# A change to a kernel

A Trainium2 kernel in Tile. Each change is traced through the code before it is run; then its result is given, and at the end why.

## The inputs

From the reference program:

~~~python
D_MODEL = 1024
BATCH = 1
SEQ = 2048
DEPTH = 1
GRID_W = 64
MIX_WIDTH = 2 * D_MODEL
HG_WIDTH = MIX_WIDTH // 2
HG_HEAD_DIM = 128
HG_HEADS = HG_WIDTH // HG_HEAD_DIM
HG_CHUNK = 32
NA_WIDTH = MIX_WIDTH - HG_WIDTH
NA_HEAD_DIM = 64
NA_HEADS = NA_WIDTH // NA_HEAD_DIM
NA_ROWS_MAX = 8
NA_KC = 16
NA_SPAN = 2 * NA_KC
IN_COLS = 5 * HG_WIDTH + 4 * NA_WIDTH
ADA_COLS = 3 * D_MODEL
DEEPNORM_ALPHA = (2 * DEPTH) ** 0.25
DEEPNORM_BETA = (8 * DEPTH) ** -0.25
LN_EPS = 1e-5
RMS_EPS = 1e-6
kernel_name = "hymba_hgrn2_natten_deepnorm_encoder"
_drawn_inputs = setup_inputs
def setup_inputs(seed: int = 0) -> dict:
    key = jax.random.key(seed)
    ks = jax.random.split(key, 12)
    f32 = jnp.float32
    x = jax.random.normal(ks[0], (BATCH, SEQ, D_MODEL), f32)
    c = jax.random.normal(ks[1], (BATCH, D_MODEL), f32)
    ada_w = jax.random.normal(ks[2], (DEPTH, D_MODEL, ADA_COLS), f32) * D_MODEL ** -0.5
    ada_b = jax.random.normal(ks[3], (DEPTH, ADA_COLS), f32) * 0.02
    w_in = jax.random.normal(ks[4], (DEPTH, D_MODEL, IN_COLS), f32) * D_MODEL ** -0.5
    lb_logits = jax.random.normal(ks[5], (2, DEPTH, HG_WIDTH), f32)
    hg_norm_g = 1.0 + 0.02 * jax.random.normal(ks[6], (DEPTH, HG_HEAD_DIM), f32)
    rpb = jax.random.normal(ks[7], (DEPTH, NA_HEADS, 2 * NA_ROWS_MAX - 1, 2 * NA_KC - 1), f32) * 0.1
    w_out = jax.random.normal(ks[8], (DEPTH, MIX_WIDTH, D_MODEL), f32) * (MIX_WIDTH ** -0.5 * DEEPNORM_BETA)
    ln_g = 1.0 + 0.02 * jax.random.normal(ks[9], (DEPTH, D_MODEL), f32)
    ln_b = 0.02 * jax.random.normal(ks[10], (DEPTH, D_MODEL), f32)
    return {"x": x, "c": c, "ada_w": ada_w, "ada_b": ada_b, "w_in": w_in, "lb_logits": lb_logits,
            "hg_norm_g": hg_norm_g, "rpb": rpb, "w_out": w_out, "ln_g": ln_g, "ln_b": ln_b}
def setup_inputs(seed=0):
    import zlib
    import numpy as np
    out = dict(_drawn_inputs(seed))
    spreads = {}
    factors = {'ada_b': 4.584, 'hg_norm_g': 68.912, 'rpb': 62.222, 'ln_g': 22.032, 'ln_b': 23.242}
    for name, (base, spread) in spreads.items():
        noise = np.random.default_rng([zlib.crc32(name.encode()), seed]).standard_normal(out[name].shape)
        drawn = base * np.exp(spread * noise) if base else spread * noise
        out[name] = __import__('jax').numpy.asarray(drawn.astype(out[name].dtype))
    for name, factor in factors.items():
        out[name] = (out[name] * factor).astype(out[name].dtype)
    return out
~~~

## The kernel

This version passes the check below. Parts that the changes do not touch are left out, as marked.

~~~python
import math
from contextlib import ExitStack, contextmanager, nullcontext
from itertools import chain
import concourse.bass as bass
import concourse.tile as tile
from concourse import mybir
from concourse.masks import make_identity
from concourse._compat import with_exitstack
F32 = mybir.dt.float32
F32R = mybir.dt.float32r
U32 = mybir.dt.uint32
AF = mybir.ActivationFunctionType
ALU = mybir.AluOpType
PSUM = bass.MemoryType.PSUM
D = 1024
SEQ = 2048
P = 128
KT = D // P
HALF = 1024
GRP = 512
# ... lines 21 to 26 left out
LN_EPS = 1e-5
PRI = 1500
RMS_EPS = 1e-6
KS = (0, 8, 24, 32)
WR = 4
@with_exitstack
def body(ctx: ExitStack, tc: tile.TileContext, t):
    nc = tc.nc
    dve, act, pool, pe = nc.vector, nc.scalar, nc.gpsimd, nc.tensor
    dma = nc.sync.dma_start
    x, out = t["x"], t["out"]
    cp = ctx.enter_context(tc.tile_pool(name="cp", bufs=1))
    pp = ctx.enter_context(tc.tile_pool(name="pp", bufs=2, space=PSUM))
    main = ctx.enter_context(ExitStack())
    hp = main.enter_context(tc.tile_pool(name="hp", bufs=1))
    wp = main.enter_context(tc.tile_pool(name="wp", bufs=2))
    sh = main.enter_context(tc.tile_pool(name="sh", bufs=2))
    cur = {}
    @contextmanager
    def psum_phase(name, psb, pmap={}):
        with tc.tile_pool(name="p" + name, bufs=1, space=PSUM, reuse_waits="tile") as q:
            cur.update(psum=q, ps=psb, map=pmap)
            yield
    @contextmanager
    def phase(name, bufs, smap={}):
        with tc.tile_pool(name=name, bufs=1, reuse_waits="tile") as p:
            cur.update(pool=p, bufs=bufs, smap=smap)
            yield
    def dram(name, shape, dt=F32):
        if name in t:
            return t[name]
        return nc.dram_tensor(name, shape, dt, kind="Internal").ap()
# ... lines 59 to 61 left out
    c_d = dram("c_d", (D,))
# ... lines 63 to 68 left out
    nv_d = [dram(f"nv{i}", (SEQ, 256)) for i in range(4)]
# ... lines 70 to 78 left out
    def nm(s):
        cnt[0] += 1
        return f"{s}_{cnt[0]}"
    def tl(tag, dt=F32, shape=None):
        if tag in cur["smap"]:
            tag = cur["smap"][tag]
            return sh.tile([P, 512], dt, tag=tag, name=nm(tag), bufs=SH[tag])
        return cur["pool"].tile([P, 512] if shape is None else shape, dt, tag=tag, name=nm(tag), bufs=cur["bufs"].get(tag, 1))
    def short(dt=F32):
        return tl("s", dt)
    def ps(tag="mx"):
        if tag == "pj":
            return pp.tile([P, 512], F32, tag=tag, name=nm("pj"))
        tag = cur["map"].get(tag, tag)
        return cur["psum"].tile([P, 512], F32, tag=tag, name=nm("ps"), bufs=cur["ps"][tag])
    act.preload_act_table_set("natural_log_exp_and_others")
    ident = cp.tile([P, P], F32, name="ident")
    make_identity(nc, ident)
    ones = cp.tile([P, P], F32R, name="ones")
    pool.memset(ones.bitcast(F32), 1.0)
    eps_ln = cp.tile([P, 1], F32, name="eps_ln")
    pool.memset(eps_ln, LN_EPS)
# ... lines 101 to 136 stand in the diff
            mod["h"] = [short(), short()]
            for i in range(2):
                dma(mod["h"][i], c_d[i * 512:(i + 1) * 512].rearrange("(o n) -> o n", o=1).to_broadcast([P, 512]))
        mod[m] = [tl("x"), tl("x")]
        for i in range(2):
            dma(mod[m][i], t["ada_w"][16 + m][:, i * 512:(i + 1) * 512])
    def gate_sum(m):
        at = adab[:, 16 + m:17 + m]
        for i, dst in enumerate((gsum[:, m:m + 1], gatec[:, m:m + 1])):
            w = mod[m][i]
            pinned(dve.tensor_tensor_reduce(w, w, mod["h"][i], scale=1.0, scalar=at, op0=ALU.mult, op1=ALU.add, accum_out=dst))
            at = dst
        if m == KT - 1:
            dma(gate_d.rearrange("m p -> p m"), gatec)
    def rstd_of(dst, var):
        n = dst.shape[1]
        v = cp.tile([P, n], F32, tag=f"rs_v{n}", name=nm("v"), bufs=2)
        dve.tensor_scalar(v, var, 1.0, LN_EPS, op0=ALU.mult, op1=ALU.add)
        l = cp.tile([P, n], F32, tag=f"rs_l{n}", name=nm("l"), bufs=2)
        act.activation(l, v, AF.Ln)
        act.activation(dst, l, AF.Exp, scale=-0.5)
        dve.tensor_mul(l, dst, dst)
        dve.tensor_mul(l, l, v)
        dve.tensor_scalar(l, l, -0.5, 1.5, op0=ALU.mult, op1=ALU.add)
        dve.tensor_mul(dst, dst, l)
    def x_load(g, pre=None):
        xs = []
        for i in range(4):
            xt = [pre if pre and i == 0 else tl("x"), tl("x")]
            r0 = g * GRP + i * P
            for a in range(2):
                dma(xt[a], x[r0:r0 + P, a * 512:(a + 1) * 512])
            xs.append(xt)
        return xs
    def x_stats(xs, pin=lambda x: x):
        mv = cp.tile([P, 4, 2], F32, tag="xmv", name=nm("xmv"), bufs=2)
        for i in range(4):
            x_stat(xs[i], mv[:, i, :], pin)
        return x_rate(mv)
    def x_stat(xt, mv, pin=lambda x: x):
        st = cp.tile([P, 2, 6], F32, tag="bnst", name=nm("bnst"), bufs=4)
        for a in range(2):
            pin(dve.bn_stats(st[:, a, :], xt[a]))
        dve.bn_aggr(mv, st)
    def x_rate(mv):
        r = cp.tile([P, 4], F32, tag="xr", name=nm("xr"), bufs=2)
        rstd_of(r, mv[:, :, 1])
        b = cp.tile([P, 4], F32, tag="xb", name=nm("xb"), bufs=2)
        dve.scalar_tensor_tensor(b, mv[:, :, 0], -1.0, r, op0=ALU.mult, op1=ALU.mult)
        return mv, r, b
    def x_scale(xs, how, a, on_act=2):
        mv, r, b = how
        for i in range(4):
            if i < on_act:
                act.activation(xs[i][a], xs[i][a], AF.Identity, scale=r[:, i:i + 1], bias=b[:, i:i + 1])
            else:
                dve.tensor_scalar(xs[i][a], xs[i][a], mv[:, i, 0:1], r[:, i:i + 1], op0=ALU.subtract, op1=ALU.mult)
    def h_piece(xs, k, hi, lo, early=False):
        pt = ps("hx")
        for i in range(4):
            pe.transpose(pt[:, i * P:(i + 1) * P], xs[i][k // 4][:, (k % 4) * P:(k % 4 + 1) * P], ident)
        tmp = short()
        act.activation(tmp, pt, AF.Identity, scale=scale1[:, k:k + 1], bias=shift[:, k:k + 1])
        if early:
            act.activation(hi, tmp, AF.Copy)
            return lambda: dve.tensor_tensor(lo, tmp, hi, op=ALU.subtract)
        dve.tensor_copy(hi, tmp)
        dve.tensor_tensor(lo, tmp, hi, op=ALU.subtract)
    hts = {}
    def h_alloc():
        for g in range(2):
            for k in range(KT):
                for s in range(2):
                    hts[g, k, s] = hp.tile([P, GRP], F32R, tag=f"h{g}_{k}_{s}", name=nm("h"))
    def load_split(src, nb, alloc=None, pri=PRI, raws=None):
        his, los = [], []
        with tc.high_priority(offset=pri):
            for i in range(nb):
                raw = raws() if raws else wp.tile([P, 512], F32, tag="wraw", name=nm("wr"), bufs=WR)
                dma(raw, src(i))
                if alloc:
                    hi, lo = alloc("wh"), alloc("wl")
                else:
                    hi = wp.tile([P, 512], F32R, tag="whi", name=nm("wh"), bufs=4)
                    lo = wp.tile([P, 512], F32R, tag="wlo", name=nm("wl"), bufs=4)
                act.activation(hi, raw, AF.Copy)
                dve.tensor_tensor(lo, raw, hi, op=ALU.subtract)
                his.append(hi)
                los.append(lo)
        return his, los
    def proj_mm(pz, his, los, g, k):
        wh = his[k // 4][:, (k % 4) * P:(k % 4 + 1) * P]
# ... lines 229 to 237 stand in the diff
                for tp in range(2):
                    for i in range(2):
                        g, o = divmod(((t2 * 2 + tp) * 2 + i) * P, GRP)
                        hh, hl = (hts[g, k, s][:, o:o + P] for s in range(2))
                        for n, (a, b) in enumerate(((hh, wh), (hh, wl), (hl, wh))):
                            pe.matmul(pzs[tp][:, i * 256:(i + 1) * 256], a, b, start=(k == 0 and n == 0 and i == 0), stop=(k == KT - 1 and n == 2), skip_group_check=True)
                if k % 2:
                    if k == KT - 1:
                        for tp, pz in enumerate(pzs):
                            v = tl("vo")
                            with tc.high_priority(offset=PRI):
                                act.activation(v, pz, AF.Copy)
                                r0 = half * HALF + (t2 * 2 + tp) * 256
# ... lines 251 to 257 stand in the diff
    def lower_bounds():
        pinned(dve.tensor_tensor(lbt, lg, lg, op=ALU.subtract))
        act.activation(lbt, lbt, AF.Exp)
        dve.reciprocal(lg, lbt)
        dve.tensor_mul(lbt, lbt, lg)
        dve.tensor_tensor(lbt, lbt, lbt, op=ALU.subtract)
        dve.tensor_scalar(l1m, lbt, -1.0, 1.0, op0=ALU.mult, op1=ALU.add)
        act.activation(l1m, l1m, AF.Ln)
    normg = cp.tile([P, 1], F32, name="normg")
    sfb, pdb, pd_i, msk = [], [], [0], {}
    def hgrn_init():
        p = cur["pool"]
        msk["mskd"] = p.tile([P, 3, 32], F32, tag="mskd", name="mskd")
        dma(msk["mskd"], t["mskd"])
        for i in range(2):
            b = p.tile([P, 2 * P], F32, tag=f"pdb{i}", name=f"pdb{i}")
# ... lines 274 to 277 left out
    def sigmoid(e):
        dve.tensor_scalar_min(e, e, ECAP)
        act.activation(e, e, AF.Ln, bias=1.0)
        act.activation(e, e, AF.Exp, scale=-1.0)
    def rms_out(u, g, o_sb, sg, tok, lag=1):
        sq = tl("t")
        act.activation(sq, o_sb, AF.Square)
# ... lines 285 to 287 left out
        dve.tensor_tensor(sl_, sq, sh_, op=ALU.subtract)
        for _ in range(lag):
            yield
        pss = ps("ss")
        pe.matmul(pss, ones, sh_, start=True, stop=False)
        pe.matmul(pss, ones, sl_, start=False, stop=True)
        r = tl("t")
        act.activation(r, pss, AF.Ln, scale=1.0 / 128.0, bias=eps_rms)
        act.activation(r, r, AF.Exp, scale=-0.5)
        dve.tensor_mul(r, r, o_sb)
        yv = tl("t")
        dve.tensor_tensor(yv, r, sg, op=ALU.mult)
# ... lines 300 to 303 left out
    KUS = 0.68
    def hgrn_dense(u, half, bygroup=False, reload=None, feed=None):
        st = {"e": {}, "q": {}, "v": {}, "sg": {}}
        def out(n, g, pz):
# ... lines 308 to 322 left out
            else:
                with tc.high_priority(offset=PRI):
                    gt = tl("gt")
# ... lines 326 to 329 left out
                sg = tl("sg")
                dve.tensor_tensor(sg, gt, r, op=ALU.mult)
                st["sg"][g] = sg
        for gs in ((0,), (1,)) if bygroup else ((0, 1),):
            for n, c0 in HCOL:
                wv = t["w_in"][(c0 + u * P) // P]
                his, los = feed.take(2) if feed else load_split(lambda i: wv[:, i * 512:(i + 1) * 512], 2)
                for g in gs:
                    pz = ps("pj")
# ... lines 339 to 350 left out
    HTOT = 2 * len(HCOL) * KT * KUS
# ... lines 352 to 492 left out
            po = ps("po")
# ... lines 494 to 542 left out
        for _ in tail:
# ... lines 544 to 546 left out
    def hgrn_tail(u, half, sgs, ubs, decs, qibs, os_, decb_all):
        R = None
# ... lines 549 to 554 left out
        for g in (1, 0):
            po = os_[g]
            pend = []
            for b in range(3, -1, -1):
# ... lines 559 to 568 left out
                R = rn
# ... lines 570 to 593 left out
                po = ps("pc")
# ... lines 595 to 600 left out
        rows = tint.rearrange("a j q r h k -> (a j q) (r h k)").rearrange("(x y) m -> y x m", y=P)
        src = bigt.rearrange("p (o m) -> p o m", o=1).to_broadcast([P, 3, 448])
        pinned(dma(rows[:, :, 0:448], src))
        pinned(dma(rows[:, :, 960:1408], src))
    def bias_rows():
        rp = cp.tile([120, 62], F32, name="rp")
        for hh in range(2):
            src = t["rpb"][0, hh * 15, 0:1]
            pinned(dma(rp[:, hh * 31:hh * 31 + 31], bass.AP(src.tensor, src.offset, [[930, 8], [31, 15], [1, 31]])))
        return rp
    def bias_tables(rp):
        nbt = tl("nb", shape=[P, 3072])
        pool.memset(nbt, BIG)
        def put(j, i0, i1, kc0, dk, s0, ds):
            n = i1 - i0
            o = j * 1024 + i0 * 64 + kc0
            dst = bass.AP(nbt.tensor, nbt[:, o:o + 1].offset, [[nbt.ap[0][0], 120], [64 + dk, n], [32, 2], [1, 16]])
            src = bass.AP(rp.tensor, rp[:, s0:s0 + 1].offset, [list(rp.ap[0]), [ds, n], [31, 2], [1, 16]])
            pinned(dve.tensor_scalar(dst, src, 8.0, None, op0=ALU.mult))
        put(0, 0, 9, 0, 0, 15, -1)
        put(0, 9, 16, 1, 1, 7, 0)
        put(1, 0, 16, 0, 1, 7, 0)
        put(2, 0, 8, 8, 1, 7, 0)
        put(2, 8, 16, 16, 0, 7, -1)
        pinned(dma(nb_d, nbt[0:120]))
    def bias_pair(p):
        src = nb_d[p * 15:(p + 1) * 15].rearrange("r (q m) -> r q m", m=64)
# ... lines 628 to 649 left out
        src, to = nv_d[p2][half * HALF + KS[j], 0:1], nw_d[p2][j, half * (HALF // 2), 0:1]
        paced(dma(flat(to, to.offset, (32 * 256, 16), (1, 32 * 256)), flat(src, src.offset, (GW * 256, 16), (1, 32 * 256))))
    def expand():
        for _ in range(8):
# ... lines 654 to 681 left out
    NCOL = (("q", 5120), ("k", 6144), ("g", 8192))
    NCOL0 = (("k", 6144), ("q", 5120), ("g", 8192))
    def evac(pt):
        raw = tl("raw")
        with tc.high_priority(offset=PRI):
            act.activation(raw, pt, AF.Copy)
        return raw
    class Feed:
# ... lines 690 to 697 left out
                        raw = wp.tile([P, 512], F32, tag="wraw", name=nm("wr"), bufs=WR)
                        dma(raw, wv[:, i * 512:(i + 1) * 512])
                        self.raws[-1].append(raw)
        def split(self, n):
            self.load(n)
            while len(self.tiles) < min(n, len(self.cts)):
                self.tiles.append(([], []))
                for raw in self.raws[len(self.tiles) - 1]:
                    hi = wp.tile([P, 512], F32R, tag="whi", name=nm("wh"), bufs=4)
                    lo = wp.tile([P, 512], F32R, tag="wlo", name=nm("wl"), bufs=4)
                    tc.keep_in_program_order(act.activation(hi, raw, AF.Copy))
                    dve.tensor_tensor(lo, raw, hi, op=ALU.subtract)
                    for x, y in zip(self.tiles[-1], (hi, lo)):
                        x.append(y)
    class Chunks:
        def __init__(self, srcs):
            self.srcs, self.raws, self.tiles, self.taken, self.due = srcs, [], [], 0, []
            self.load(WR)
        def load(self, n):
            while len(self.raws) < min(n, len(self.srcs)):
                with tc.high_priority(offset=PRI):
                    raw = wp.tile([P, 512], F32, tag="wraw", name=nm("wr"), bufs=WR)
                    dma(raw, self.srcs[len(self.raws)])
                    self.raws.append(raw)
        def split(self):
            n = len(self.tiles)
            if n == len(self.srcs):
                return
            raw = self.raws[n]
            hi = wp.tile([P, 512], F32R, tag="whi", name=nm("wh"), bufs=4)
            lo = wp.tile([P, 512], F32R, tag="wlo", name=nm("wl"), bufs=4)
            pinned(act.activation(hi, raw, AF.Copy))
            dve.tensor_tensor(lo, raw, hi, op=ALU.subtract)
            self.tiles.append((hi, lo))
            self.load(n + 1 + WR)
        def free(self, lag=2):
            self.due.append(lag)
        def tick(self):
            self.due = [n - 1 for n in self.due]
            while self.due and self.due[0] <= 0:
                self.due.pop(0)
                self.split()
        def take(self, n):
            self.taken += n
            return Part(self, self.taken - n, 0), Part(self, self.taken - n, 1)
    class Part:
        def __init__(self, feed, at, s):
            self.feed, self.at, self.s = feed, at, s
# ... lines 746 to 752 stand in the diff
            r += [t["w_in"][c // P + u][:, i * 512:(i + 1) * 512] for _, c in NCOL0 for i in range(2)]
        return r + [t["w_in"][c // P][:, i * 512:(i + 1) * 512] for _, c in HCOL for i in range(2)]
    def first_stream(st, feed):
        if st.p % 2 == 0:
            for _ in vproj(t["w_v"][st.p // 2], nv_d[st.p // 2], 0, feed):
                feed.tick()
                yield 2.9
        todo = []
        for n, c in NCOL0:
            his, los = feed.take(2)
            for g in range(2):
                pz = ps("pj")
                for k in range(KT):
                    proj_mm(pz, his, los, g, k)
                    if k == KT - 1:
                        st.raws[n][g] = evac(pz)
                        todo = [(n, g)]
                    if g == 1 and k % 4 == 3:
                        feed.free()
                    feed.tick()
                    if k == 1 and todo:
                        st.piece(*todo.pop())
                    yield KUS
        st.piece(*todo.pop())
    def natten_stream(p, half, feed=None, bygroup=False):
        raws = {n: [None, None] for n, _ in NCOL}
        def gen():
            for gs in ((0,), (1,)) if bygroup else ((0, 1),):
                for n, c in NCOL:
                    if feed:
# ... lines 783 to 786 left out
                        his, los = feed.tiles[i]
                    else:
                        wv = t["w_in"][(c + p * P) // P]
                        his, los = load_split(lambda i: wv[:, i * 512:(i + 1) * 512], 2)
                    for g in gs:
                        pz = ps("pj")
# ... lines 793 to 800 left out
    NLEN = 2 * len(NCOL) * KT * KUS
    VLEN = 8 * 2.9
# ... lines 803 to 808 left out
    KBASE = (0, 4)
    KPIECE = (((0, 8, 0, 0), (8, 12, 1, 0)), ((0, 8, "k0", 0), (8, 12, "k1", 0), (12, 16, 0, 0), (16, 20, 0, 256), (20, 28, 1, 0)))
    keysets = []
    mirrors = []
    class Prep:
# ... lines 814 to 821 left out
        def src(self, n, R):
# ... lines 823 to 870 left out
        def piece(self, n, g):
            if n == "k":
                self.k(g)
                dma(nk_d[self.p][:, 256:768] if g else nk_d[self.p][:, 0:256], self.raws[n][g] if g else self.raws[n][g][:, 256:512])
            elif g:
                dma({"q": nq_d, "g": ng_d}[n][self.p], self.raws[n][g])
            elif n == "q":
                self.q(0)
            else:
                self.gate(0)
# ... lines 881 to 885 left out
    class Natten:
# ... lines 887 to 900 left out
                scs = [ps("sc"), ps("sc")]
# ... lines 902 to 941 left out
        def turned(self, R, ss):
            nch = (TILE[R][1] * 32 + P - 1) // P
            pts = []
            for hh, s in enumerate(ss):
                ptp = ps("pt")
                for c in range(nch):
                    pe.transpose(ptp[:, c * P:(c + 1) * P], s[:, c * P:(c + 1) * P], ident)
                pt = tl("pt")
# ... lines 950 to 958 left out
                self.po[R] = ps("po")
# ... lines 960 to 986 left out
    def natten_woven(st, nxt, pipe, extra=None, finish=False):
# ... lines 988 to 996 left out
        if st.half == 0:
            for i in (0, 2):
# ... lines 999 to 1005 left out
                yield 2
                tasks(i + 1)
            if finish:
                sums(pipe, 0)
                yield 1
            return
        for i in range(0, len(n.order), 2):
            R, js = n.order[i][0], [j for _, j in n.order[i:i + 2]]
            soft = n.scores(R, js)
            pipe.append([n, R, js[0], soft[0]()])
            sums(pipe, 3)
            yield 1
            turn(pipe, 3)
            pipe.append([n, R, js[1], soft[1]()])
            yield 2
            tasks(i)
            turn(pipe, 3)
            yield 1
            tasks(i + 1)
    def turn(pipe, n):
        if len(pipe) >= n:
            m, r, c, ss = pipe[-n]
            pipe[-n][3] = m.turned(r, ss)
    def sums(pipe, keep):
        while len(pipe) > keep:
            m, r, c, pts = pipe.pop(0)
            m.sums(r, c, pts)
    SH = {"e": 8, "q": 4, "vt": 4, "gt": 2, "sg": 4, "bk": 4}
    HPS = ({"tr": 1, "pu": 1, "pa": 1, "pb": 1, "po": 2}, {"ss": "po", "pc": "po"})
    SPS = ({"sc": 2, "pt": 2, "po": 2}, {"hx": "pt"})
# ... lines 1036 to 1133 stand in the diff
                st.piece(n, g)
        for _ in range(2):
            feed.free(0)
# ... lines 1137 to 1143 stand in the diff
        pipe, xs = [], {}
        def rows(g):
            xs[g] = x_load(2 + g)
        how = {}
        def stats(g):
            how[g] = x_stats(xs[g], pinned)
        def scale(g, a):
            x_scale(xs[g], how[g], a)
        def piece(g, k):
            a, b = short(F32R), short(F32R)
            h_piece(xs[g], k, a, b)
            dma(hs[k][:, 0, g * GRP:(g + 1) * GRP], a.bitcast(F32))
            dma(hs[k][:, 1, g * GRP:(g + 1) * GRP], b.bitcast(F32))
        slots = {i: [] for i in range(32)}
        slots[0].append((bias_pair, 1))
        for m in range(8):
# ... lines 1160 to 1162 left out
        for g, i in ((0, 10), (1, 21)):
            slots[i].append((rows, g))
            slots[i + 1].append((stats, g))
            slots[i + 2].append((scale, g, 0))
            slots[i + 3].append((scale, g, 1))
            for k in range(KT):
                slots[i + 3 + k].append((piece, g, k))
        for u in range(2, 8):
            slots[4 * u - 6].append((bias_pair, u))
        for w in range(8):
            extra = {i: slots[4 * w + i] for i in range(4)}
            if w < 7:
                nxt = Prep(w + 1, 0, {n: [None, None] for n, _ in NCOL})
                dense, total, steps = first_stream(nxt, feed), NLEN + (0 if w % 2 == 0 else VLEN), 8
            else:
                nxt, dense, total, steps = None, hgrn_dense(0, 0, feed=feed), HTOT, 9
# ... lines 1179 to 1181 left out
    def border_dense(dense):
# ... lines 1183 to 1187 left out
        yield from vstream(1)
# ... lines 1189 to 1195 left out
    def weave(mix, dense, total, steps, last=0, lead=0.0):
        got, done, cum = [], [0.0], 0.0
        def upto(x):
            while done[0] < x and not got:
                try:
                    done[0] += next(dense)
                except StopIteration as e:
                    got.append(e.value)
        share = HTOT / total if last else 1.0
        upto(lead)
        while True:
            try:
                cum += next(mix)
            except StopIteration as e:
                tail = e.value
                break
            upto(lead + (total * share - lead) * cum / steps)
        if last:
            for i, _ in enumerate(tail):
                upto(total * (share + (1 - share) * (i + 1) / last))
        upto(1e9)
# ... lines 1217 to 1227 stand in the diff
                hts[g, k, s] = hp.tile([P, GRP], F32R, tag=f"h{g}_{k}_{s}", name=nm("h"))
                dma(hts[g, k, s].bitcast(F32), hs[k][:, s, g * GRP:(g + 1) * GRP])
    with psum_phase("h", *HPS), phase("h", HB, SMH), tc.manual_schedule(engines={mybir.EngineType.PE}):
        hgrn_init()
        aside.append(wo_prepare())
        aside.append(expand())
        tail = iter(())
        for i in range(16):
            half, u = divmod(i, 8)
            if i < 15:
                nxt = hgrn_dense((i + 1) % 8, (i + 1) // 8, i in (6, 7), reload if i == 6 else None)
                tail, st = weave(hgrn(u, half, st, tail), nxt, HTOT, HSUM, lead=20 * KUS if i == 0 else 0.0)
            else:
                raws, dense = natten_stream(0, 1)
                st0 = Prep(0, 1, raws)
                for n in ("q", "k0", "k1", "g"):
                    st0.fetch(n)
                weave(hgrn(u, half, st, tail), border_dense(dense), BTOT, HSUM, 9)
    wo, parts = {}, {}
    def load_wo(k, n, hi, lo, eng):
        raw = tl("wr")
        dma(raw, t["w_out"][k * P:(k + 1) * P, n * 512:(n + 1) * 512])
        act.activation(hi, raw, AF.Copy)
        eng.tensor_tensor(lo, raw, hi, op=ALU.subtract)
        wo[k, n] = (hi, lo)
    turns = []
    def in_turn(dst, src):
        with ExitStack() as stack:
            for z in turns[-1:] + mirrors[-4:]:
                stack.enter_context(tc.issue_after(z.ins))
            turns.append(pinned(dma(dst, src)))
# ... lines 1259 to 1264 left out
        raw = alloc() if alloc else wp.tile([P, 512], F32, tag="wraw", name=nm("yr"), bufs=WR)
        put(raw.rearrange("p (a b) -> p a b", b=P), yq[q][:, :, tt * P:(tt + 1) * P])
        return raw
    def y_load(tt, q, alloc=None):
        raw = y_raw(tt, q)
        if alloc:
            hi, lo = alloc(), alloc()
        else:
            hi = wp.tile([P, 512], F32R, tag="whi", name=nm("yh"), bufs=4)
            lo = wp.tile([P, 512], F32R, tag="wlo", name=nm("yl"), bufs=4)
        act.activation(hi, raw, AF.Copy)
        pool.tensor_tensor(lo, raw, hi, op=ALU.subtract)
# ... lines 1277 to 1282 left out
    def y_split(*tts, alloc=None):
        for tt in tts:
            for q in range(2):
                if alloc:
                    hi, lo = (tl(z, F32R) for z in alloc)
                else:
                    hi = wp.tile([P, 512], F32R, tag="whi", name=nm("yh"), bufs=4)
                    lo = wp.tile([P, 512], F32R, tag="wlo", name=nm("yl"), bufs=4)
# ... lines 1291 to 1293 left out
    def y_mm(pz, n, q, yhl, i, first, last):
        kk = slice(i * P, (i + 1) * P)
        yh, yl = yhl
        wh, wl = wo[q * 4 + i, n]
# ... lines 1298 to 1306 left out
    def out_stream(tts):
        blocks = [(n, tt) for n in range(2) for tt in tts]
        pz = {}
        def half(b, q, i):
            n, tt = b
            if q == 0 and i == 0:
                pz[b] = ps("pj")
# ... lines 1314 to 1337 left out
        st = cp.tile([P, 2, 6], F32, tag="bnst", name=nm("bnst"), bufs=4)
# ... lines 1339 to 1349 left out
        mv = cp.tile([P, 2], F32, tag="bnmv", name=nm("bnmv"), bufs=4)
# ... lines 1351 to 1358 left out
    NE = 4
# ... lines 1360 to 1363 left out
        st = st0
# ... lines 1365 to 1372 left out
        for _ in range(12):
# ... lines 1374 to 1376 left out
        feed = Feed(cts)
        feed.at = 0
# ... lines 1379 to 1405 left out
        pzs = {}
# ... lines 1407 to 1414 left out
        for src, tag in ((t["ln_g"], "lnc"), (t["ln_b"], "lnc"), (gate_row, "lnd")):
# ... lines 1416 to 1450 left out
    off, low, fw = i // 16 != j // 16, i < 16, i <= j
# ... lines 1452 to 1466 left out
~~~

## The check

Each version is built for the chip and then run in the instruction-level simulator with its race detector on. The run must end, and the outputs must be finite and agree with the reference within bounds. A version can fail by a data race, a semaphore race, a deadlock, NaN or inf, wrong values, a read of memory that it has not written, or a refusal by the build. The simulator fills memory that was never written with NaN and refuses most reads of bytes that still belong to an earlier tile. Tile gives a tile its slot at its first write; tiles of one tag take their slots in the order in which the code first writes them, while other ready work may be reordered; a deadlock over slots is found when the kernel is built.

## Change 1, to the kernel above

~~~diff
--- before.py
+++ after.py
@@ -101,36 +101,17 @@
     eps_rms = cp.tile([P, 1], F32, name="eps_rms")
     pool.memset(eps_rms, RMS_EPS)
     adab = cp.tile([P, 24], F32, name="adab")
-    dma(adab, t["ada_b"])
     adab1 = cp.tile([P, KT], F32, name="adab1")
     shift = cp.tile([P, KT], F32, name="shift")
     scale1 = cp.tile([P, KT], F32, name="scale1")
     gatec = cp.tile([P, KT], F32, name="gatec")
     mod = {}
     def pinned(ins):
-        return tc.keep_in_program_order(ins)
+        return ins if cur.get("manual") else tc.keep_in_program_order(ins)
     def paced(ins):
         mm = next(i for i in reversed(nc.cur_bb.bb.instructions) if i.engine == mybir.EngineType.PE)
         tc.add_manual_dep(ins.ins, mm.name, mybir.DependencyInfo(mybir.DependencyClass.Sync, mybir.DependencyReason.DATA), reason="paced")
         return ins
-    def mod_init():
-        mod["c"] = tl("cb", shape=[P, D])
-        cs = [cp.tile([P, KT], F32, name=f"cs{i}") for i in range(2)]
-        dma(cs[0], t["c"])
-        act.activation(cs[1], cs[0], AF.Exp, scale=-1.0)
-        sigmoid(cs[1])
-        dve.tensor_mul(cs[1], cs[0], cs[1])
-        act.dma_start(c_d.rearrange("(p k) -> p k", k=KT), cs[1])
-        act.dma_start(mod["c"], c_d.rearrange("(o n) -> o n", o=1).to_broadcast([P, D]))
-        dve.tensor_scalar(adab1, adab[:, 8:16], 1.0, 1.0, op0=ALU.mult, op1=ALU.add)
-    def mod_load(k):
-        for j in (k, 8 + k):
-            mod["w", j] = tl("ada", shape=[P, D])
-            dma(mod["w", j], t["ada_w"][j])
-    def mod_sum(k):
-        for j, dst, bias in ((k, shift, adab), (8 + k, scale1, adab1)):
-            w, c = mod["w", j], slice(k, k + 1)
-            pinned(dve.tensor_tensor_reduce(w, w, mod["c"], scale=1.0, scalar=bias[:, c], op0=ALU.mult, op1=ALU.add, accum_out=dst[:, c]))
     gsum = cp.tile([P, KT], F32, name="gsum")
     def gate_load(m):
         if m == 0:
@@ -229,9 +210,9 @@
         wl = los[k // 4][:, (k % 4) * P:(k % 4 + 1) * P]
         for n, (a, b) in enumerate(((wh, hts[g, k, 0]), (wh, hts[g, k, 1]), (wl, hts[g, k, 0]))):
             pe.matmul(pz, a, b, start=(k == 0 and n == 0), stop=(k == KT - 1 and n == 2))
-    def vproj(src, dst, half, feed=None):
-        his, los = feed.take(4) if feed else load_split(lambda i: src[:, i * 512:(i + 1) * 512], 4)
-        for t2 in range(2):
+    def vproj(src, dst, half, feed=None, w=None, t2s=(0, 1)):
+        his, los = w or (feed.take(4) if feed else load_split(lambda i: src[:, i * 512:(i + 1) * 512], 4))
+        for t2 in t2s:
             pzs = [ps("pj"), ps("pj")]
             for k in range(KT):
                 wh, wl = (w[k // 2][:, (k % 2) * 256:(k % 2 + 1) * 256] for w in (his, los))
@@ -251,7 +232,7 @@
                                 dma(dst[r0:r0 + 256].rearrange("(i p) c -> p i c", p=P), v.rearrange("p (i c) -> p i c", c=256))
                     if feed and t2:
                         feed.free(1)
-                    yield None
+                    yield k
     lbt = cp.tile([P, 16], F32, name="lbt")
     l1m = cp.tile([P, 16], F32, name="l1m")
     lg = cp.tile([P, 16], F32, name="lbl")
@@ -746,7 +727,7 @@
         def __getitem__(self, i):
             return self.feed.tiles[self.at + i][self.s]
     def first_srcs():
-        r = [t["w_v"][0][:, i * 512:(i + 1) * 512] for i in range(4)]
+        r = []
         for u in range(1, 8):
             if u % 2 == 0:
                 r += [t["w_v"][u // 2][:, i * 512:(i + 1) * 512] for i in range(4)]
@@ -1036,98 +1017,234 @@
     NPS0 = ({"sp": 4, "po": 1, "hx": 1}, {"sc": "sp", "pt": "sp"})
     NPS = ({"sp": 4, "po": 2}, {"sc": "sp", "pt": "sp"})
     HB = {"c": 3, "qi0": 1, "qi1": 2, "v": 2, "pm": 1, "ub": 1, "Sf": 5, "Sb": 5, "pd": 1, "dec": 4, "decb": 1, "dsuf": 1, "g": 3, "ei": 1, "de": 2, "ke": 1, "kx": 1, "qx": 1, "x": 4, "t": 2, "cl": 3, "rh": 1, "rl": 1}
-    SB_ = {"cb": 1, "ada": 6, "x": 16, "nb": 1}
+    SB_ = {"cb": 1, "ada": 6, "x": 8, "nb": 1}
     NB0 = {"V": 6, "pbuf": 4, "pt": 4, "yv": 1, "bias": 3, "x": 8, "s": 3}
     NB1 = {"V": 6, "pbuf": 5, "pt": 4, "yv": 1, "bias": 3, "Q": 6}
-    SMS = {"raw": "e", "s": "sg", "w1": "q", "w2": "vt", "w2l": "gt"}
+    SMS = {"bk": "bk", "vo": "vt", "raw": "e", "s": "sg", "w1": "q", "w2": "vt", "w2l": "gt"}
     SM0 = {"raw": "e", "Q": "q", "sg": "sg", "e": "e", "q": "q", "vo": "vt", "gt": "gt"}
     SMH = {"e": "e", "q": "q", "vo": "vt", "gt": "gt", "sg": "sg", "raw": "e", "bk": "bk"}
     SM1 = {"px": "gt", "raw": "e", "sg": "sg", "vo": "vt", "bk": "bk", "V2": "q", "wr": "vt"}
     def startup():
-        pre = tl("x")
-        mod_init()
-        xs, how, ws = {0: x_load(0, pre)}, {}, [([], []) for _ in NCOL]
-        mod_load(0)
+        xs = [[tl("x", shape=[P, D]) for _ in range(4)] for _ in range(2)]
+        mv = [cp.tile([P, 4, 2], F32, tag="xmv", name=nm("xmv"), bufs=2) for _ in range(2)]
+        how = [None, None]
+        mod["c"] = tl("cb", shape=[P, D])
+        scratch = tl("nb", shape=[P, 3072])
+        spread, junk = scratch[:, 0:D], scratch[:, D:2 * D]
+        KQG = (1, 0, 2)
         wraw = [[tl("raw"), tl("raw")] for _ in NCOL]
-        def w_load(i, a):
-            dma(wraw[i][a], t["w_in"][NCOL[i][1] // P][:, a * 512:(a + 1) * 512])
-        def w_split(i, a):
+        vraw = [None] * 4
+        ws, vw = [([None, None], [None, None]) for _ in NCOL], ([None] * 4, [None] * 4)
+        rows = {n: [None, None] for n, _ in NCOL}
+        def x_get(g, *tiles):
+            for i in tiles:
+                r0 = g * GRP + i * P
+                dma(xs[g][i], x[r0:r0 + P, :])
+        def ada_get(*js):
+            for j in js:
+                mod["w", j] = tl("ada", shape=[P, D])
+                dma(mod["w", j], t["ada_w"][j])
+        def w_get(a, *blocks):
+            for i in blocks:
+                dma(wraw[i][a], t["w_in"][NCOL[i][1] // P][:, a * 512:(a + 1) * 512])
+        def v_get(i):
+            vraw[i] = wp.tile([P, 512], F32, tag="wraw", name=nm("wr"), bufs=WR)
+            dma(vraw[i], t["w_v"][0][:, i * 512:(i + 1) * 512])
+        def w_high(i, a):
             if i:
-                hi, lo = tl(f"w{i}", F32R), tl("w2l" if i == 2 else "w1", F32R)
+                ws[i][0][a], ws[i][1][a] = tl(f"w{i}", F32R), tl("w2l" if i == 2 else "w1", F32R)
             else:
-                hi = wp.tile([P, 512], F32R, tag="whi", name=nm("wh"), bufs=4)
-                lo = wp.tile([P, 512], F32R, tag="wlo", name=nm("wl"), bufs=4)
-            act.activation(hi, wraw[i][a], AF.Copy)
-            dve.tensor_tensor(lo, wraw[i][a], hi, op=ALU.subtract)
-            ws[i][0].append(hi)
-            ws[i][1].append(lo)
-        for i in range(3):
-            w_load(i, 0)
-        mod_load(1)
-        mod_load(2)
-        how[0] = x_stats(xs[0])
-        x_scale(xs[0], how[0], 0, 4)
-        acc = {(0, 0): ps("pj"), (1, 0): ps("pj"), (2, 0): ps("sc"), (0, 1): ps("sc"), (1, 1): ps("po"), (2, 1): ps("po")}
-        rows = {n: [None, None] for n, _ in NCOL}
-        mv1 = cp.tile([P, 4, 2], F32, tag="xmv", name=nm("xmv"), bufs=2)
-        more = {}
-        def mod_step(k):
-            mod_sum(k)
-            if k + 3 < KT:
-                mod_load(k + 3)
-        def second_x():
-            xs[1] = x_load(1)
-            for i in range(3):
-                w_load(i, 1)
-        def second_stats(*tiles):
+                if a == 0:
+                    for z in range(2):
+                        ws[i][0][z] = wp.tile([P, 512], F32R, tag="whi", name=nm("wh"), bufs=4)
+                        ws[i][1][z] = wp.tile([P, 512], F32R, tag="wlo", name=nm("wl"), bufs=4)
+            act.activation(ws[i][0][a], wraw[i][a], AF.Copy)
+        def w_low(i, a, eng=pool):
+            eng.tensor_tensor(ws[i][1][a], wraw[i][a], ws[i][0][a], op=ALU.subtract)
+        def v_high(i):
+            if i < 2:
+                vw[0][i] = wp.tile([P, 512], F32R, tag="whi", name=nm("wh"), bufs=4)
+                vw[1][i] = wp.tile([P, 512], F32R, tag="wlo", name=nm("wl"), bufs=4)
+            else:
+                vw[0][i], vw[1][i] = tl("bk", F32R), tl("bk", F32R)
+            act.activation(vw[0][i], vraw[i], AF.Copy)
+        def v_low(i):
+            pool.tensor_tensor(vw[1][i], vraw[i], vw[0][i], op=ALU.subtract)
+        def mod_half(j, k):
+            dst, bias = (scale1, adab1) if j else (shift, adab)
+            w, c = mod["w", 8 * j + k], slice(k, k + 1)
+            dve.tensor_tensor_reduce(w, w, mod["c"], scale=1.0, scalar=bias[:, c], op0=ALU.mult, op1=ALU.add, accum_out=dst[:, c])
+        def stat_dve(g, i):
+            x_stat((xs[g][i][:, 0:512], xs[g][i][:, 512:D]), mv[g][:, i, :])
+        def stat_act(g, i):
+            s = cp.tile([P, 3], F32, tag="xsum", name=nm("xsum"), bufs=3)
+            act.activation(junk, xs[g][i], AF.Identity, accum_out=s[:, 0:1])
+            act.activation(s[:, 1:2], s[:, 0:1], AF.Copy, scale=-1.0 / D)
+            act.activation(mv[g][:, i, 0:1], s[:, 0:1], AF.Copy, scale=1.0 / D)
+            act.activation(junk, xs[g][i], AF.Square, bias=s[:, 1:2], accum_out=s[:, 2:3])
+            act.activation(mv[g][:, i, 1:2], s[:, 2:3], AF.Copy, scale=1.0 / D)
+        def rate(g, between=()):
+            r = cp.tile([P, 4], F32, tag="xr", name=nm("xr"), bufs=2)
+            v = cp.tile([P, 4], F32, tag="rs_v4", name=nm("v"), bufs=2)
+            l = cp.tile([P, 4], F32, tag="rs_l4", name=nm("l"), bufs=2)
+            dve.tensor_scalar(v, mv[g][:, :, 1], 1.0, LN_EPS, op0=ALU.mult, op1=ALU.add)
+            act.activation(l, v, AF.Ln)
+            act.activation(r, l, AF.Exp, scale=-0.5)
+            for f, *a in between:
+                f(*a)
+            dve.tensor_mul(l, r, r)
+            dve.tensor_mul(l, l, v)
+            dve.tensor_scalar(l, l, -0.5, 1.5, op0=ALU.mult, op1=ALU.add)
+            dve.tensor_mul(r, r, l)
+            b = cp.tile([P, 4], F32, tag="xb", name=nm("xb"), bufs=2)
+            dve.scalar_tensor_tensor(b, mv[g][:, :, 0], -1.0, r, op0=ALU.mult, op1=ALU.mult)
+            how[g] = r, b
+        def scale_act(g, lo, hi, tiles=(0, 1, 2, 3)):
+            r, b = how[g]
             for i in tiles:
-                x_stat(xs[1][i], mv1[:, i, :])
-            if 3 in tiles:
-                how[1] = x_rate(mv1)
-                x_scale(xs[1], how[1], 0, 4)
-        def head(g, k):
-            return h_piece(xs[g], k, hts[g, k, 0], hts[g, k, 1], True)
-        def split_second():
-            for i in range(3):
-                w_split(i, 1)
+                z = xs[g][i][:, lo:hi]
+                act.activation(z, z, AF.Identity, scale=r[:, i:i + 1], bias=b[:, i:i + 1])
+        def scale_dve(g, lo, hi, tiles):
+            for i in tiles:
+                z = xs[g][i][:, lo:hi]
+                dve.tensor_scalar(z, z, mv[g][:, i, 0:1], how[g][0][:, i:i + 1], op0=ALU.subtract, op1=ALU.mult)
+        def turn_x(g, k):
+            pt = ps("hx")
+            for i in range(4):
+                pe.transpose(pt[:, i * P:(i + 1) * P], xs[g][i][:, k * P:(k + 1) * P], ident)
+            return pt
+        tmps = {}
+        def high(g, k, pt):
+            tmps[g, k] = short()
+            act.activation(hts[g, k, 0], pt, AF.Identity, scale=scale1[:, k:k + 1], bias=shift[:, k:k + 1])
+            act.activation(tmps[g, k], pt, AF.Identity, scale=scale1[:, k:k + 1], bias=shift[:, k:k + 1])
+        def low(g, k, eng):
+            eng.tensor_tensor(hts[g, k, 1], tmps[g, k], hts[g, k, 0], op=ALU.subtract)
+        def dense(acc, g, k):
+            for n, (s, z) in enumerate(((0, 0), (1, 0), (0, 1))):
+                for i in KQG:
+                    pe.matmul(acc[i], ws[i][s][k // 4][:, (k % 4) * P:(k % 4 + 1) * P], hts[g, k, z], start=(k == 0 and n == 0), stop=(k == KT - 1 and n == 2))
+        def values(pzs, k):
+            vh, vl = (w[k // 2][:, (k % 2) * 256:(k % 2 + 1) * 256] for w in vw)
+            hh, hl = hts[0, k, 0], hts[0, k, 1]
+            for part in (((hh, vh), (hh, vl)), ((hl, vh),)):
+                for o in range(4):
+                    for a, w in part:
+                        pe.matmul(pzs[o // 2][:, o % 2 * 256:(o % 2 + 1) * 256], a[:, o * P:(o + 1) * P], w,
+                                  start=(k == 0 and o % 2 == 0 and w is vh and a is hh), stop=(k == KT - 1 and a is hl), skip_group_check=True)
+        cs = [cp.tile([P, KT], F32, name=f"cs{i}") for i in range(2)]
+        dma(cs[0], t["c"])
+        x_get(0, 0, 1)
+        dma(adab, t["ada_b"])
+        x_get(0, 2, 3)
+        ada_get(0)
+        w_get(0, 1)
+        ada_get(8)
+        w_get(0, 0, 2)
+        ada_get(1, 9)
+        v_get(0)
+        ada_get(2, 10)
+        v_get(1)
+        act.activation(cs[1], cs[0], AF.Exp, scale=-1.0)
+        sigmoid(cs[1])
+        dve.tensor_mul(cs[1], cs[0], cs[1])
+        pool.tensor_tensor(spread.rearrange("p (q k) -> p q k", k=KT), ident.rearrange("p (q o) -> p q o", o=1).to_broadcast([P, P, KT]),
+                           cs[1].rearrange("p (o k) -> p o k", o=1).to_broadcast([P, P, KT]), op=ALU.mult)
+        stat_dve(0, 0)
+        stat_act(0, 1)
+        dve.tensor_scalar(adab1, adab[:, 8:16], 1.0, 1.0, op0=ALU.mult, op1=ALU.add)
+        for a in range(2):
+            pc = ps("sc")
+            pe.matmul(pc, ones.bitcast(F32), spread[:, a * 512:(a + 1) * 512], start=True, stop=True)
+            act.activation(mod["c"][:, a * 512:(a + 1) * 512], pc, AF.Copy)
+        stat_dve(0, 2)
+        stat_dve(0, 3)
+        warm = ps("po")
+        for i in range(20):
+            pe.transpose(warm[:, 0:P], xs[0][3][:, 0:P], ident)
+        rate(0, [(mod_half, 0, 0)])
+        w_high(1, 0)
+        w_low(1, 0)
+        scale_act(0, 0, P)
+        mod_half(1, 0)
+        w_high(0, 0)
+        w_low(0, 0)
+        w_high(2, 0)
+        pt = turn_x(0, 0)
+        high(0, 0, pt)
+        w_low(2, 0, dve)
+        mod_half(0, 1)
+        low(0, 0, dve)
+        mod_half(1, 1)
+        scale_act(0, P, 2 * P)
+        v_high(0)
+        v_low(0)
         def asks():
-            more["feed"] = Chunks(first_srcs())
-            more["rp"] = bias_rows()
+            dma(c_d.rearrange("(p k) -> p k", k=KT), cs[1])
+            got["feed"] = Chunks(first_srcs())
+            got["rp"] = bias_rows()
             bias_fill()
             dma(lg, t["lb_logits"])
             dma(normg, t["hg_norm_g"])
         def tables():
-            bias_tables(more["rp"])
+            bias_tables(got["rp"])
             bias_pair(0)
-        order = [(0, 0), (0, 1), (0, 2), (0, 3), (1, 0), (1, 1), (0, 4), (1, 2), (1, 3), (0, 5), (1, 4), (0, 6), (1, 5), (0, 7), (1, 6), (1, 7)]
-        ahead = {(0, 0): [(mod_step, 1)], (0, 1): [(mod_step, 2)], (0, 2): [(mod_step, 3), (second_stats, 0)], (0, 3): [(second_stats, 1, 2, 3)],
-                 (1, 0): [(split_second,)], (1, 1): [(mod_step, 4), (x_scale, xs[0], how[0], 1, 4)], (1, 2): [(mod_step, 5)],
-                 (0, 5): [(mod_step, 6)], (0, 6): [(mod_step, 7)]}
-        after = {(1, 1): [(lambda: x_scale(xs[1], how[1], 1, 4),)], (1, 3): [(asks,)], (0, 6): [(tables,)], (0, 7): [(lambda: more["feed"].split(),)], (1, 6): [(lambda: more["feed"].split(),)]}
-        def piece(g, k):
-            low = head(g, k)
-            for f, *a in ahead.get((g, k), []):
+        got = {}
+        loads = {0: [(w_get, 1, 1, 0, 2), (v_get, 2), (ada_get, 3, 11)], 1: [(ada_get, 4, 12), (x_get, 1, 0, 1)], 2: [(ada_get, 5, 13), (v_get, 3), (ada_get, 6, 14)],
+                 3: [(x_get, 1, 2, 3), (ada_get, 7, 15)]}
+        first = {1: [(scale_act, 0, 2 * P, 4 * P)], 3: [(scale_act, 0, 512, D, (2, 3))], 6: [(scale_act, 1, 0, P)], 7: [(scale_act, 1, P, 512)]}
+        last = {1: [(v_high, 1), (v_low, 1)],
+                2: [(scale_dve, 0, 512, D, (0, 1)), (w_high, 1, 1), (w_low, 1, 1), (w_high, 0, 1), (w_low, 0, 1)],
+                3: [(w_high, 2, 1), (w_low, 2, 1), (v_high, 2), (v_low, 2)],
+                4: [(stat_act, 1, 0)], 5: [(v_high, 3), (v_low, 3), (stat_act, 1, 1), (stat_dve, 1, 2), (stat_dve, 1, 3), (rate, 1)]}
+        def run(jobs):
+            for f, *a in jobs:
                 f(*a)
-            low()
-        mod_step(0)
-        second_x()
-        w_split(0, 0)
-        piece(0, 0)
-        w_split(1, 0)
-        w_split(2, 0)
-        for n, (g, k) in enumerate(order):
-            if n + 1 < len(order):
-                piece(*order[n + 1])
-            for f, *a in after.get((g, k), []):
-                f(*a)
-            for i in range(3):
-                proj_mm(acc[i, g], *ws[i], g, k)
-        for gg in range(2):
-            for i in range(3):
-                rows[NCOL[i][0]][gg] = evac(acc[i, gg])
-        feed = more["feed"]
-        return rows, feed
-    def first_half(raws, feed):
+        acc, pzs = {1: ps("pj"), 0: ps("pj"), 2: ps("sc")}, [ps("po"), ps("po")]
+        for k in range(KT):
+            run(loads.get(k, []))
+            if k + 2 < KT:
+                mod_half(0, k + 2)
+                mod_half(1, k + 2)
+            run(first.get(k, []))
+            dense(acc, 0, k)
+            if k < KT - 1:
+                pt = turn_x(0, k + 1)
+                high(0, k + 1, pt)
+                low(0, k + 1, pool)
+                run(last.get(k, []))
+                values(pzs, k)
+        pt = turn_x(1, 0)
+        rows["k"][0] = evac(acc[1])
+        high(1, 0, pt)
+        for i, n in ((0, "q"), (2, "g")):
+            rows[n][0] = tl("raw")
+            dve.tensor_copy(rows[n][0], acc[i])
+        low(1, 0, dve)
+        values(pzs, KT - 1)
+        acc = {1: ps("sc"), 0: ps("pj"), 2: ps("pj")}
+        for k in range(KT):
+            if k < KT - 1:
+                pt = turn_x(1, k + 1)
+                high(1, k + 1, pt)
+                low(1, k + 1, dve)
+            if k == 0:
+                scale_dve(1, 512, D, (0, 1, 2, 3))
+                for tp in range(2):
+                    v = tl("vo")
+                    if tp:
+                        act.activation(v, pzs[tp], AF.Copy)
+                    else:
+                        dve.tensor_copy(v, pzs[tp])
+                    dma(nv_d[0][tp * 256:(tp + 1) * 256].rearrange("(i p) c -> p i c", p=P), v.rearrange("p (i c) -> p i c", c=256))
+                asks()
+            if k == 3:
+                tables()
+            dense(acc, 1, k)
+        for i, n in ((1, "k"), (0, "q"), (2, "g")):
+            rows[n][1] = evac(acc[i])
+        return rows, got["feed"], vw
+    def first_half(raws, feed, vw):
         st = Prep(0, 0, raws)
         for n, _ in NCOL0:
             for g in range(2):
@@ -1137,7 +1254,9 @@
         feed.tick()
         for j in (0, 1, 3):
             st.table("top", j)
-        for _ in vproj(t["w_v"][0], nv_d[0], 0, feed):
+        for k in vproj(None, nv_d[0], 0, None, vw, (1,)):
+            if k < 4:
+                feed.free(1)
             feed.tick()
         for c in range(3):
             st.v(c)
@@ -1217,11 +1336,13 @@
         return tail, got[0]
     h_alloc()
     with tc.manual_schedule(engines={mybir.EngineType.PE}):
-        with psum_phase("st", *SPS), phase("st", SB_, SMS), tc.manual_schedule(engines={getattr(mybir.EngineType, e) for e in ("PE", "SP", "Activation", "DVE")}):
-            raws, feed = startup()
+        with psum_phase("st", *SPS), phase("st", SB_, SMS), tc.manual_schedule(engines={getattr(mybir.EngineType, e) for e in ("PE", "SP", "Activation", "DVE", "Pool")}):
+            cur["manual"] = True
+            raws, feed, vw = startup()
+            cur["manual"] = False
         with psum_phase("n0", *NPS0), phase("n0", NB0, SM0):
             natten_init(4, 0)
-            st = first_half(raws, feed)
+            st = first_half(raws, feed, vw)
     def reload(g):
         for k in range(KT):
             for s in range(2):
~~~

### Trace

1. The diff, hunk by hunk.
 - 101: the `adab` DMA moves into `startup`; `pinned` becomes a no-op while `cur["manual"]` is set; `mod_init`, `mod_load`, `mod_sum` go.
 - 229/251: `vproj` gains `w` and `t2s`, and yields `k`.
 - 746: `first_srcs` drops its four `w_v[0]` chunks.
 - 1036: `x` becomes 8 tiles of [P, D]; `SMS` gains `bk` and `vo`; `startup` is rewritten (tags x, ada, cb, nb, raw/e, q, vt, gt, sg, bk, wraw, whi, wlo; PSUM pj, sc, po, pt).
 - 1137: `first_half` passes `vw`, runs only `t2 = 1`, and calls `feed.free(1)` for `k < 4`.
 - 1217: Pool joins the manually ordered engines.

2. Space. `x` was 16 x 2 KiB and is 8 x 4 KiB, the same 32 KiB. The `cb`, `ada` and `nb` budgets are unchanged. `xsum` adds a few bytes. `bk` is in `sh` already. PSUM keeps pj 2, sc 2, pt 2, po 2, which is 8 banks.

3. Is `mod["c"]` right without the DRAM round trip? `spread[p, q*8+k] = ident[p,q]*cs1[p,k]`, and a matmul with ones sums over p, giving `cs1[q,k]` at column `q*8+k`. The old path wrote `c_d` as `(p k)`, the same order. Both operands are F32 (`ones.bitcast(F32)`), and each half of 512 columns fills one bank. The Pool multiply touches SBUF only. `c_d` is still written, in `asks`, before the gate loads of the next phase.

4. `ada` has six slots, and SP runs in program order. Before the loop tiles 0, 8, 1, 9, 2, 10 are loaded. `mod_half` for columns 0 and 1 is also written before the loop, freeing four. k=0 loads 3, 11; k=1 loads 4, 12, into those four. k=2 loads 5, 13, 6, 14, needing 2, 10 (summed at k=0) and 3, 11 (summed at k=1). k=3 loads 7, 15, needing 4, 12, summed at k=2. Every release is written earlier than the load that needs it. `mod_half(., k+2)` reads column 5 at k=3, loaded at k=2, and column 7 at k=5, loaded at k=3. `high(0, k+1)` uses a column summed one trip earlier. No cycle.

5. Is x scaled before each transpose? Group 0: columns 0:128 and 128:256 before the loop; 256:512 by `first[1]` before `turn_x(0,2)`; 512:1024 by `last[2]` (tiles 0, 1) and `first[3]` (tiles 2, 3), before `turn_x(0,4)` at k=3. Group 1: loads at k=1 and k=3; statistics at k=4 and 5; `rate(1)` ends `last[5]`; 0:128 at k=6, 128:512 at k=7, the rest at k=0 of the second loop, before `turn_x(1,4)`. Every column is scaled once.

6. Statistics on ScalarE. `stat_act` sums x, makes minus the mean and the mean, then takes `Square` with bias minus the mean; the sum over D is the population variance. The Trainium skill gives ACTIVATE as func(scale*in+bias) with an accumulator output. All tiles are F32. Same-engine reads of accumulator outputs need semaphores by that page; Tile tracks `s`. `junk` is never read. `rate` repeats the Newton step of `rstd_of`.

7. Weights. `dense` reads half a=1 from k=4; `last[2]` writes blocks 1 and 0, `last[3]` block 2. `values` reads `vw[k//2]`: index 0 is written before the loop, 1 at `last[1]`, 2 at `last[3]`, 3 at `last[5]` for k=6. `last[k]` runs before `values(pzs, k)`, so all come first. Slots: q holds four `w1` tiles; vt two `w2` plus two `vo` = 4; gt two; bk four; whi two for `ws[0]` plus two for `vw` = 4, wlo alike.

8. e has eight slots: six `wraw` and then six evacuations. The ninth tile needs a `wraw` released; all six are read by `w_high`/`w_low` up to `last[3]`, while evacuations start after k=7. Six live rows fit. sg: each `tmp` is freed by its `low`, written right after its `high` (the k=0 one two lines later), so four suffice.

9. PSUM. sc: pc0, pc1, then `acc[2]`, then the new `acc[1]`; both pc tiles are copied early. po: `warm` has writes only and frees its bank after 20 transposes, then `pzs` takes both banks. pj: the two first accumulators are copied before the second loop writes them. hx uses pt, each tile read by two activations before its reuse.

10. Does `values` lose partial sums? `start` holds for k=0, even o, `(hh, vh)` alone. It clears the bank's bits; o=1 then writes disjoint columns without start, overwriting where the bits are clear and adding later. The Trainium skill's PSUM page allows this for disjoint columns when the start is on the first matmul of the bank. At k=0 the order is o=0 hh*vh, hh*vl, then o=1, so nothing of o=1 is cleared. Good; o maps to token block o, as in `vproj`'s `r0` with `t2 = 0`. `nv_d[0]` gets rows 0:512 here and 512:1024 from `t2s=(1,)`.

11. `split` count against the four whi slots. A first reading of `if k < 4: feed.free(1)` as four splits would give 2 + 4 = 6 tiles for four slots, a deadlock.

12. Correction to 11: `yield k` stands inside `if k % 2:`, so k is 1, 3, 5, 7; `VLEN = 8 * 2.9` agrees with four yields per `t2`. Splits occur at k=1 and k=3 only. The two `free(0)` splits take the slots of `ws[0]`, finished in startup. The split at k=1 needs `vw[0][0]`, last read by the k=1 matmuls already written; at k=3 `vw[0][1]` likewise. Indices 2 and 3 are in bk. Four tiles are held at the end, matching the old state (eight split, four consumed). Stream 1 then takes chunk 0, the k weights of u=1, since `first_srcs` dropped exactly the four removed chunks.

13. wraw: four `vraw`, then the four loads of `Chunks`, after `v_low(3)`. `nb`: `tables` at k=3 follows the last `junk` write at k=5 of the first loop and the `spread` matmuls. Its `pool.memset` waits for those.

14. `high` makes hi by rounding on ACT and tmp from the same PSUM; `low` subtracts in SBUF, so Pool is legal. `w or (...)` gets a nonempty tuple, and the inner generator's `w` has its own scope. `cur["manual"]` is reset before the next phase, and within startup the engines of all formerly pinned instructions are manual.

15. Among the lines left out are parts of `bias_fill` and `bias_pair`, unchanged by the diff. The riskiest access is the split into the slots of `vw`, closed by `yield k` under `if k % 2`; the next is the shared-bank accumulation, closed by `o % 2 == 0 and w is vh and a is hh`. No fault was found; the forecast is that the version passes.

Verdict before the run: it passes the check (chance of passing: 83 in 100).

### Result

The version passed the check. It also gave the right result on a Trainium2 chip.

## Why change 1 passed

A near version deadlocked:

~~~text
DeadlockException: Deadlock detected!
Tile bk_114_457 (needed by I-459, InstTensorTensor from kernel.py::1072) is waiting for a slot of tag 'bk' of pool 'st' (bufs=1); all of that tag's slots are held by bk_113_456.
If the tiles on a line above must be live at the same time, raise bufs= for their tag or give some of them another tag.
  line 1584, in kernel: with tile.TileContext(nc, schedule_with_timeline_sim=True) as tc:
~~~

From that version to this one:

~~~diff
--- before.py
+++ after.py
@@ -1021,5 +1021,5 @@
     NB0 = {"V": 6, "pbuf": 4, "pt": 4, "yv": 1, "bias": 3, "x": 8, "s": 3}
     NB1 = {"V": 6, "pbuf": 5, "pt": 4, "yv": 1, "bias": 3, "Q": 6}
-    SMS = {"raw": "e", "s": "sg", "w1": "q", "w2": "vt", "w2l": "gt"}
+    SMS = {"bk": "bk", "vo": "vt", "raw": "e", "s": "sg", "w1": "q", "w2": "vt", "w2l": "gt"}
     SM0 = {"raw": "e", "Q": "q", "sg": "sg", "e": "e", "q": "q", "vo": "vt", "gt": "gt"}
     SMH = {"e": "e", "q": "q", "vo": "vt", "gt": "gt", "sg": "sg", "raw": "e", "bk": "bk"}
~~~

`startup` keeps four `bk` tiles live at once: `vw[0][2], vw[1][2] = tl("bk", F32R), tl("bk", F32R)` and the same pair for index 3. `values` reads index 2 at k=4 and 5 and index 3 at k=6 and 7, and `vw` is then handed to `first_half`, after phase `st` has closed. The entry `"bk": "bk"` in `SMS` makes `tl` allocate from the outer pool `sh` with `SH["bk"]` = 4 slots, so four tiles fit and outlive the phase.

The near version lacked the `bk` and `vo` entries. `tl` then falls to `cur["bufs"].get(tag, 1)`, and `SB_` has no `bk`, which gives the message's "tag 'bk' of pool 'st' (bufs=1)". The named tiles are consecutive. The waiting InstTensorTensor is likely `v_low(2)`, and the holder the high half written by `v_high(2)`. That subtraction reads the high half while needing a slot for the low half, and later matmuls read both, so the slot cannot be freed.

The rule, that live tiles of a tag need as many slots, comes from the message; the count comes from the code. Without its entry, `vo` would also have had one slot in `st`; its effect was not run separately.

The trace in hindsight. The forecast was right. Step 7 decided it by counting "bk four", with step 2's "`bk` is in `sh` already"; neither quoted the `SMS` entry that sends `tl` there, and step 15 ranked other accesses as riskier. Step 8 says "the k=0 one two lines later": `low(0, 0, dve)` is the third line after `high(0, 0, pt)`, and `low(1, 0, dve)` also comes later, after two raw copies; at most a few tiles are live, so four slots still suffice. Step 6 credits the need for a semaphore on same-engine reads of accumulator outputs to the page on ACTIVATE; the Trainium skill states it on its VectorE page, and the conclusion stands. Step 11's "2 + 4 = 6 tiles" was false and step 12 corrected it: splits come at k=1 and 3, giving 4. Step 3's order of `c_d` against the gate loads rests partly on left-out lines. The pass settles the slot doubts of steps 7, 8 and 12 for the build.

To carry over. When a change calls a tag helper with a tag new to a phase, check that phase's tag map and slot count: an unmapped tag that the phase's `bufs` does not list either silently gets one slot here in the phase's own pool, too few for tiles that must be live together.
